# A change to a kernel

A Trainium2 kernel in Tile for eight cores. Each change is traced through the code before it is run; then its result is given, and at the end why.

## The inputs

From the reference program:

~~~python
D_MODEL = 1024
BATCH = 1
SEQ = 1024
DEPTH = 2
CHUNK = 64
HEAD_DIM = 64
A_Q_HEADS = 8
A_KV_HEADS = 2
A_WINDOW = 128
A_WINDOW_CHUNKS = A_WINDOW // CHUNK
B_HEADS = 8
SB_BLOCK = 128
C_HEADS = 16
C_LEFT_CHUNKS = 8
C_REL_CLIP = 256
C_REL_SIZE = (CHUNK - 1) + C_REL_CLIP + 1
T5_BUCKETS = 32
T5_MAX_DIST = 128
N_GROUPS = 4
EXPERTS_PER_GROUP = 8
N_EXPERTS = N_GROUPS * EXPERTS_PER_GROUP
D_EXPERT = 512
MOE_TOP_K = 2
MOE_BLOCK = 128
DEEPNORM_ALPHA = (2 * DEPTH) ** 0.25
DEEPNORM_BETA = (8 * DEPTH) ** -0.25
LN_EPS = 1e-5
NEG_INF = -1e30
N_EVEN = (DEPTH + 1) // 2
N_ODD = DEPTH // 2
A_Q_W = A_Q_HEADS * HEAD_DIM
A_KV_W = A_KV_HEADS * HEAD_DIM
B_W = B_HEADS * HEAD_DIM
AB_SPLIT_SIZES = (A_Q_W, A_KV_W, A_KV_W, B_W, B_W, B_W)
AB_IN = sum(AB_SPLIT_SIZES)
AB_OUT = A_Q_W + B_W
C_W = C_HEADS * HEAD_DIM
kernel_name = "hybrid_swa_stickbreak_chunkattn_hmoe"
_drawn_inputs = setup_float32
def setup_float32(seed: int = 0) -> dict:
    key = jax.random.key(0)
    ks = jax.random.split(key, 18)
    f32 = jnp.float32
    nrm = lambda k, shape, sc: jax.random.normal(k, shape, f32) * sc
    return {
        "x": nrm(ks[0], (BATCH, SEQ, D_MODEL), 1.0),
        "ab_w_in": nrm(ks[1], (N_EVEN, D_MODEL, AB_IN), D_MODEL ** -0.5),
        "ab_w_out": nrm(ks[2], (N_EVEN, AB_OUT, D_MODEL), AB_OUT ** -0.5 * DEEPNORM_BETA),
        "ab_sinks": nrm(ks[3], (N_EVEN, A_Q_HEADS), 0.5),
        "t5_bias": nrm(ks[4], (T5_BUCKETS, A_Q_HEADS), 0.5),
        "c_w_in": nrm(ks[5], (N_ODD, D_MODEL, 3 * C_W), D_MODEL ** -0.5),
        "c_w_out": nrm(ks[6], (N_ODD, C_W, D_MODEL), C_W ** -0.5 * DEEPNORM_BETA),
        "c_rel_bias": nrm(ks[7], (N_ODD, C_HEADS, C_REL_SIZE), 0.5),
        "ln_gain": 1.0 + nrm(ks[8], (DEPTH, 2, D_MODEL), 0.02),
        "ln_bias": nrm(ks[9], (DEPTH, 2, D_MODEL), 0.02),
        "moe_w_group": nrm(ks[10], (DEPTH, D_MODEL, N_GROUPS), D_MODEL ** -0.5),
        "moe_b_group": nrm(ks[11], (DEPTH, N_GROUPS), 0.01),
        "moe_w_router": nrm(ks[12], (DEPTH, N_GROUPS, D_MODEL, EXPERTS_PER_GROUP), D_MODEL ** -0.5),
        "moe_b_router": nrm(ks[13], (DEPTH, N_GROUPS, EXPERTS_PER_GROUP), 0.01),
        "moe_w_gate": nrm(ks[14], (DEPTH, N_EXPERTS, D_MODEL, D_EXPERT), D_MODEL ** -0.5),
        "moe_w_up": nrm(ks[15], (DEPTH, N_EXPERTS, D_MODEL, D_EXPERT), D_MODEL ** -0.5),
        "moe_w_down": nrm(ks[16], (DEPTH, N_EXPERTS, D_EXPERT, D_MODEL), D_EXPERT ** -0.5 * DEEPNORM_BETA),
    }
def setup_float32(seed=0):
    import zlib
    import numpy as np
    out = dict(_drawn_inputs(seed))
    spreads = {}
    factors = {'ab_sinks': 25.416,
     'c_rel_bias': 2.957,
     'moe_b_group': 17.033,
     'moe_b_router': 7.258,
     't5_bias': 2.956}
    for name, (base, spread) in spreads.items():
        noise = np.random.default_rng([zlib.crc32(name.encode()), seed]).standard_normal(out[name].shape)
        drawn = base * np.exp(spread * noise) if base else spread * noise
        out[name] = jnp.asarray(drawn.astype(out[name].dtype))
    for name, factor in factors.items():
        out[name] = (out[name] * factor).astype(out[name].dtype)
    return out
def setup_inputs():
    return {k: jnp.asarray(v).astype(jnp.bfloat16) for k, v in setup_float32(0).items()}
~~~

## The kernel

This version passes the check below. Parts that the changes do not touch are left out, as marked.

~~~python
import numpy as np
import ml_dtypes
import concourse.bass as bass
import concourse.tile as tile
from concourse import mybir
from concourse.kernels.custom_comms.mesh import (
    tile_mesh_allgather_device,
    tile_mesh_alltoall_device,
    tile_mesh_einops_device,
)
ACT = mybir.ActivationFunctionType
ALU = mybir.AluOpType
AX = mybir.AxisListType
BF = mybir.dt.bfloat16
F32 = mybir.dt.float32
F16 = mybir.dt.float16
U32 = mybir.dt.uint32
RG = [list(range(8))]
NEG = -1e30
ALPHA = float((2 * 2) ** 0.25)
EPS = 1e-5
IA = 1.0 / ALPHA
C = 24
NE = 4
M = NE * C
def input_shard_spec():
    every = ("core_a", "core_b", "hbm")
    return {
        "moe_w_gate": (None, every, None, None),
        "moe_w_up": (None, every, None, None),
        "moe_w_down": (None, every, None, None),
    }
def _t5_bucket(rel):
    nb, max_exact = 16, 8
    ret = np.where(rel > 0, nb, 0)
    n = np.abs(rel)
    nf = np.maximum(n, 1).astype(np.float32)
    large = max_exact + (
        np.log(nf / np.float32(max_exact)) / np.float32(np.log(128 / max_exact)) * np.float32(nb - max_exact)
    ).astype(np.int32)
    large = np.minimum(large, nb - 1)
    return ret + np.where(n < max_exact, n, large)
def _constants():
    p = np.arange(128)
    ident = np.eye(128)
    tri = -(p[:, None] >= p[None, :]).astype(np.float32)
    nones = -np.ones((128, 128))
    upper = (p[:, None] < p[None, :]).astype(np.float32)
    anti = (p[:, None] + p[None, :] == 127).astype(np.float32)
    onehot = np.zeros((128, 384))
    r = np.arange(383)
    onehot[_t5_bucket(r - 255), r] = 1.0
    return np.concatenate([ident, tri, nones, upper, anti, onehot], axis=1).astype(ml_dtypes.bfloat16)
def kernel(tc, ins, outs):
    nc = tc.nc
    pid = nc.partition_id()
    x_in, out = ins["x"], outs[0]
    ctx = []
    def enter(guard):
        obj = guard.__enter__()
        ctx.append(guard)
        return obj
    const = enter(tc.sbuf_pool(name="const", bufs=1))
    wpool = enter(tc.sbuf_pool(name="wpool", bufs=2))
    pools = [wpool, wpool]
    keep = enter(tc.sbuf_pool(name="keep", bufs=1))
    psum1 = enter(tc.psum_pool(name="psum1", bufs=2))
    wide = [None]
    def open_wide(name):
        wide[0] = tc.psum_pool(name=name, bufs=1)
        return wide[0].__enter__()
    def close_wide():
        wide[0].__exit__(None, None, None)
    psum = [open_wide("wide0")]
    def pbank(shape, dtype=F32, name="pbank"):
        return psum1.tile(shape, dtype, name=name, tag="b1", bufs=2)
    def pbig(shape, dtype=F32, name="pbig"):
        return psum[0].tile(shape, dtype, name=name, tag="big", bufs=3)
    def after(inst, *others):
        for o in others:
            tc.add_manual_dep(
                inst.ins,
                o.ins.name,
                mybir.DependencyInfo(mybir.DependencyClass.Sync, mybir.DependencyReason.DATA),
                reason="bulk loads behind the small ones",
            )
    def act_set(name, pin=True):
        ins_ = nc.scalar.preload_act_table_set(name)
        if pin:
            tc.keep_in_program_order(ins_)
        return ins_
    act_set("softplus")
    flip = [0]
    fence = []
    def evac(dst, src, scale=None):
        flip[0] ^= 1
        if flip[0]:
            if scale is None:
                nc.vector.tensor_copy(dst, src)
            else:
                nc.vector.tensor_scalar_mul(dst, src, scale)
        elif scale is None:
            nc.scalar.copy(dst, src)
        else:
            nc.scalar.mul(dst, src, scale)
    cst = const.tile([128, 1024], BF, name="cst")
    nc.sync.dma_start(out=cst[:], in_=nc.inline_tensor(_constants(), name="cst_table")[:, :])
    ident, tri, nones, upper, anti = (cst[:, i * 128 : (i + 1) * 128] for i in range(5))
    oh5 = cst[0:32, 640 : 640 + 383]
    dram = enter(tc.tile_pool(name="dram", bufs=1, space=bass.MemoryType.DRAM))
    ph0 = tc.sbuf_pool(name="ph0", bufs=1)
    p0 = ph0.__enter__()
    wo = p0.tile([128, 8, 1024], BF, name="wo")
    qkvt = [p0.tile([128, 1024], BF, name=n) for n in ("qT", "kT")] + [p0.tile([128, 8, 128], BF, name="v")]
    yT = p0.tile([128, 1024], BF, name="yT")
    outer0 = p0
    ph0a = tc.sbuf_pool(name="ph0a", bufs=1)
    p0 = ph0a.__enter__()
    xT = p0.tile([128, 8, 1024], BF, name="xT")
    wqk = p0.tile([128, 8, 384], BF, name="wqk")
    ph0x = tc.sbuf_pool(name="ph0x", bufs=1)
    p0 = ph0x.__enter__()
    xin = p0.tile([128, 8, 1024], BF, name="xin")
    w_ab = ins["ab_w_in"][0].rearrange("(t p) n -> p t n", p=128)
    kvh = pid // 4
    def load_x(lo, hi):
        for t in range(lo, hi):
            nc.sync.dma_start(out=xin[:, t, :], in_=x_in[0, t * 128 : (t + 1) * 128, :])
    def load_wab(*cols):
        for dst, src in cols:
            nc.sync.dma_start(out=wqk[:, :, dst : dst + 64], in_=w_ab[:, :, bass.ds(src, 64)])
    load_x(0, 4)
    load_wab((0, pid * 64), (64, pid * 64 + 768), (128, kvh * 64 + 512), (192, pid * 64 + 1280))
    load_x(4, 8)
    load_wab((256, kvh * 64 + 640), (320, pid * 64 + 1792))
    xown = const.tile([128, 1024], BF, name="xown")
    nc.sync.dma_start(out=xown[:], in_=x_in[0, bass.ds(pid * 128, 128), :])
    sink = const.tile([128, 1], BF, name="sink")
    nc.gpsimd.dma_start(out=sink[:], in_=ins["ab_sinks"][0:1, bass.ds(pid, 1)].partition_broadcast(128))
    t5c = const.tile([32, 1], BF, name="t5c")
    nc.gpsimd.dma_start(out=t5c[:], in_=ins["t5_bias"][:, bass.ds(pid, 1)])
    rel = const.tile([128, 2, 3], BF, name="rel")
    for h in range(2):
        for kt in range(3):
            n = 128 if kt < 2 else 64
            nc.gpsimd.dma_start(
                out=rel[0:n, h, kt : kt + 1],
                in_=ins["c_rel_bias"][0, bass.ds(pid * 2 + h, 1), kt * 128 : kt * 128 + n].rearrange("o n -> n o"),
            )
    wr = const.tile([128, 2, 8, 40], BF, name="wr")
    rb = const.tile([1, 2, 40], BF, name="rb")
    ones1 = const.tile([1, 128], BF, name="ones1")
    nc.vector.memset(ones1[:], 1.0)
    nc.vector.memset(wr[:, :, :, 4:8], 0.0)
    nc.vector.memset(rb[:, :, 4:8], NEG)
    for l in range(2):
        nc.sync.dma_start(out=wr[:, l, :, 0:4], in_=ins["moe_w_group"][l].rearrange("(t p) g -> p t g", p=128))
        for g in range(4):
            nc.sync.dma_start(
                out=wr[:, l, :, 8 + 8 * g : 16 + 8 * g],
                in_=ins["moe_w_router"][l, g].rearrange("(t p) e -> p t e", p=128),
            )
        nc.sync.dma_start(out=rb[:, l, 0:4], in_=ins["moe_b_group"][l : l + 1, :])
        nc.sync.dma_start(out=rb[:, l, 8:40], in_=ins["moe_b_router"][l : l + 1].rearrange("o g e -> o (g e)"))
    w1 = const.tile([128, 8, 384], BF, name="w1")
    w_c = ins["c_w_in"][0].rearrange("(t p) n -> p t n", p=128)
    nhalf = const.tile([128, 1], F32, name="nhalf")
    nc.vector.memset(nhalf[:], -0.5)
    iota = const.tile([128, 8 * M], F16, name="iota")
    nc.gpsimd.iota(iota[:], pattern=[[1, 8 * M]], base=0, channel_multiplier=0, allow_small_or_imprecise_dtypes=True)
    lnt = {}
    def load_ln(l, *behind):
        for nm in ("ln_gain", "ln_bias"):
            lnt[nm] = keep.tile([128, 2, 1024], BF, name=nm)
            dma = nc.sync.dma_start(
                out=lnt[nm][:].rearrange("p k n -> p (k n)"),
                in_=ins[nm][l : l + 1].rearrange("o k n -> o (k n)").partition_broadcast(128),
            )
            after(dma, *behind)
    load_ln(0)
    def load_weights(l, experts, *behind):
        tiles = []
        for e in experts:
            g = pools[e // 2].tile([128, 8, 512], BF, name="wg", tag="wg")
            u = pools[e // 2].tile([128, 8, 512], BF, name="wu", tag="wu")
            d = pools[e // 2].tile([128, 4, 1024], BF, name="wd", tag="wd")
            for dst, nm in ((g, "moe_w_gate"), (u, "moe_w_up"), (d, "moe_w_down")):
                dma = nc.sync.dma_start(out=dst[:], in_=ins[nm][l, e].rearrange("(t p) f -> p t f", p=128))
                after(dma, *behind)
            tiles.append((g, u, d))
        return tiles
    def toeplitz(name, vec, width, n):
        buf = dram.tile([128, width], BF, name=name + "_d")
        nc.sync.dma_start(out=buf[:], in_=vec)
        res = const.tile([128, n], BF, name=name)
        b = buf[:]
        src = bass.AP(b.tensor, b.offset + 127, [[width - 1, 128], [1, n]])
        fence.append(nc.sync.dma_start(out=res[:], in_=src))
        return res
    qdone = [None]
    def project_qk(tiles, w, h, rhs_of, which=(0, 1)):
        for i, dst in [(k, tiles[k]) for k in which]:
            ps = pbank([128, 512])
            for d in range(8):
                nc.tensor.matmul(
                    ps[:], lhsT=w[:, d, i * 128 : (i + 1) * 128], rhs=rhs_of(d, h), start=d == 0, stop=d == 7
                )
            if i == 0:
                qdone[0] = nc.scalar.mul(dst[:, h * 512 : (h + 1) * 512], ps[:], 0.125)
            else:
                nc.vector.tensor_copy(dst[:, h * 512 : (h + 1) * 512], ps[:])
    def project_v(tiles, w, lhs_of):
        for t2 in range(2):
            ps = pbank([128, 4, 128])
            for t in range(4):
                for d in range(8):
                    nc.tensor.matmul(
                        ps[:, t, :], lhsT=lhs_of(d, t2 * 4 + t), rhs=w[:, d, 256:384], start=d == 0, stop=d == 7
                    )
            evac(tiles[2][:, t2 * 4 : t2 * 4 + 4, :], ps[:])
    def transpose_x(t2):
        pt = pbig([128, 2, 8, 128], BF, name="pt")
        for t in range(2):
            for d in range(8):
                nc.tensor.transpose(pt[:, t, d, :], xin[:, 2 * t2 + t, d * 128 : (d + 1) * 128], ident)
        for t in range(2):
            o = (2 * t2 + t) * 128
            evac(xT[:, :, o : o + 128], pt[:, t])
    def bias_a():
        t5b = const.tile([32, 128], BF, name="t5b")
        nc.vector.tensor_copy(t5b[:], t5c[:].to_broadcast([32, 128]))
        pv = pbank([128, 383])
        nc.tensor.matmul(pv[:], lhsT=t5b[:], rhs=oh5, start=True, stop=True)
        vec5 = p0.tile([128, 383], BF, name="vec5")
        nc.vector.tensor_copy(vec5[:], pv[:])
        biasA = toeplitz("biasA", vec5[:], 383, 256)
        nc.gpsimd.memset(biasA[0:64, 0:64], NEG)
        nc.gpsimd.memset(biasA[0:64, 192:256], NEG)
        nc.gpsimd.memset(biasA[64:128, 0:128], NEG)
        negt = const.tile([128, 128], BF, name="negt")
        nc.vector.memset(negt[:], NEG)
        return biasA, negt
    biasC = []
    def bias_c():
        for h in range(2):
            vecc = keep.tile([128, 767], BF, name=f"vecc{h}")
            pv2 = pbank([128, 320])
            for kt in range(3):
                n = 128 if kt < 2 else 64
                relb = keep.tile([128, 128], BF, name=f"relb{h}{kt}")
                nc.vector.tensor_copy(relb[0:n, :], rel[0:n, h, kt : kt + 1].to_broadcast([n, 128]))
                r0 = 702 - 128 * kt - (n - 1) - 383
                nc.tensor.matmul(
                    pv2[:, r0 : r0 + n], lhsT=relb[0:n, :], rhs=anti[0:n, 128 - n : 128], start=True, stop=True
                )
            nc.vector.tensor_copy(vecc[:, 383:703], pv2[:])
            nc.vector.tensor_copy(vecc[:, 0:383], vecc[:, 383:384].to_broadcast([128, 383]))
            nc.vector.memset(vecc[:, 703:767], 0.0)
            bc = toeplitz(f"biasC{h}", vecc[:], 767, 640)
            nc.gpsimd.memset(bc[0:64, 576:640], NEG)
            nc.gpsimd.memset(bc[64:128, 0:64], NEG)
            biasC.append(bc)
    x_cols = lambda d, h: xT[:, d, h * 512 : (h + 1) * 512]
    v = qkvt[2]
    vps = []
    def v_tile(t):
        if t % 4 == 0:
            vps.append(pbank([128, 4, 128], name="vps"))
        for d in range(8):
            nc.tensor.matmul(
# ... lines 271 to 276 left out
        if t % 4 == 3:
            nc.vector.tensor_copy(v[:, t - 3 : t + 1, :], vps[-1][:])
    with tc.manual_schedule(engines={mybir.EngineType.PE, mybir.EngineType.DVE, mybir.EngineType.Activation}):
        transpose_x(0)
        transpose_x(1)
# ... lines 282 to 290 left out
    for k in range(2):
        dma = nc.sync.dma_start(
            out=wo[64 * k : 64 * k + 64, :, :],
            in_=ins["ab_w_out"][0, 512 * k : 512 * k + 512, :].rearrange("(r p) n -> p r n", p=64),
        )
        after(dma, *fence)
    weights = load_weights(0, (0, 1), *fence)
    ph0x.__exit__(None, None, None)
    ph0b = tc.sbuf_pool(name="ph0b", bufs=1)
    p0 = ph0b.__enter__()
    def scores_b(kb, between=()):
        W = 1024 - 128 * kb
# ... lines 303 to 322 left out
    def b_softplus(kb):
        W, z, pieces = scores_b(kb)
        s = p0.tile([128, W], BF, name=f"sp{kb}")
        nc.scalar.activation(s[:], z[:, 0:W], ACT.Softplus)
        nc.gpsimd.tensor_tensor(s[:, 0:128], s[:, 0:128], upper, op=ALU.mult)
        sp[kb] = s
        if kb < 7:
            tail = p0.tile([128, W - 128], BF, name=f"tail{kb}")
            if kb < 6:
                nc.vector.tensor_add(tail[:, 128:], sp[kb + 1][:, 128:], tails[kb + 1][:])
            nc.vector.tensor_copy(tail[:, 0:128], sp[kb + 1][:, 0:128])
            tails[kb] = tail
    def b_weights(kb, i2=None):
        if i2 is None:
            W, z, pieces = scores_b(kb)
        else:
            ps = pbank([128, 2, 256], name="psA")
            W, z, pieces = scores_b(kb, [lambda j=j: a_scores(ps, 2 * i2 + j, j) for j in range(2)])
            a_softmax(ps, i2)
        for a, n in pieces:
            nc.tensor.matmul(
                z[:, a : a + n], lhsT=tri, rhs=sp[kb][:, a : a + n], start=False, stop=kb == 7, skip_group_check=True
            )
        for a, n in pieces:
            lo = max(a, 128)
            if lo < a + n:
                nc.tensor.matmul(
                    z[:, lo : a + n],
                    lhsT=nones,
                    rhs=tails[kb][:, lo - 128 : a + n - 128],
                    start=False,
                    stop=True,
                    skip_group_check=True,
                )
        w = p0.tile([128, W], BF, name=f"wB{kb}")
        nc.scalar.activation(w[:], z[:, 0:W], ACT.Exp)
        nc.vector.tensor_tensor(w[:, 0:128], w[:, 0:128], upper, op=ALU.mult)
        wB[kb] = w
    pob = []
    def b_values_start():
        for h in range(2):
            pob.append(pbank([128, 512], name=f"pob{h}"))
    def b_values(kb):
        base = kb * 128
        for h in range(2):
            lo, hi = max(base, h * 512), (h + 1) * 512
            if lo < hi:
                nc.tensor.matmul(
                    pob[h][64:128, lo - h * 512 : 512],
                    lhsT=v[:, kb, 64:128],
                    rhs=wB[kb][:, lo - base : hi - base],
                    start=kb == 4 * h + 3,
                    stop=kb == 0,
                    skip_group_check=True,
                )
    sinkf = const.tile([128, 1], F32, name="sinkf")
    nc.vector.tensor_copy(sinkf[:], sink[:])
    mx = p0.tile([128, 8], F32, name="mx")
    nmx = p0.tile([128, 8], F32, name="nmx")
    sums = p0.tile([128, 8], F32, name="sums")
    esk = p0.tile([128, 8], F32, name="esk")
    pA = p0.tile([128, 8, 256], BF, name="pA")
    def a_scores(ps, i, j):
        lo = 0 if i else 128
        nc.tensor.matmul(
            ps[:, j, lo:256],
            lhsT=qT[0:64, i * 128 : (i + 1) * 128],
            rhs=kT[0:64, (i - 1) * 128 + lo : (i + 1) * 128],
            start=j == 0,
            stop=False,
            skip_group_check=True,
        )
    def a_softmax(ps, i2):
        for j in range(2):
            i = 2 * i2 + j
            if i == 0:
                nc.tensor.matmul(ps[:, j, 0:128], lhsT=ident, rhs=negt[:], start=False, stop=True, skip_group_check=True)
            lo = 0 if i else 128
            nc.tensor.matmul(
                ps[:, j, lo:256], lhsT=ident, rhs=biasA[:, lo:256], start=False, stop=True, skip_group_check=True
            )
        s2 = slice(2 * i2, 2 * i2 + 2)
        nc.vector.reduce_max(out=mx[:, s2], in_=ps[:], axis=AX.X)
        nc.vector.tensor_scalar(nmx[:, s2], mx[:, s2], sinkf[:], -1.0, op0=ALU.max, op1=ALU.mult)
        for j in range(2):
            i = 2 * i2 + j
            nc.scalar.activation(
                pA[:, i, :], ps[:, j, :], ACT.Exp, bias=nmx[:, i : i + 1], scale=1.0, accum_out=sums[:, i : i + 1]
            )
        nc.scalar.activation(esk[:, s2], nmx[:, s2], ACT.Exp, bias=sinkf[:], scale=1.0)
        nc.vector.tensor_add(sums[:, s2], sums[:, s2], esk[:, s2])
        nc.vector.reciprocal(sums[:, s2], sums[:, s2])
# ... lines 415 to 417 left out
    def a_transpose(i4):
        pt = pbank([128, 4, 2, 128], BF, name="ptA")
        for j in range(4):
            i = 4 * i4 + j
            for k in range(2):
                nc.tensor.transpose(pt[:, j, k, :], pA[:, i, k * 128 : (k + 1) * 128], ident)
        ptS = p0.tile([128, 4, 2, 128], BF, name="ptS", tag="ptS", bufs=2)
        nc.vector.tensor_copy(ptS[:], pt[:])
        return ptS
    def a_values(i4, ptS):
        po = pbank([128, 512], name="poA")
        for j in range(4):
            i = 4 * i4 + j
            dst = po[0:64, j * 128 : (j + 1) * 128]
            if i > 0:
                nc.tensor.matmul(dst, lhsT=v[:, i - 1, 0:64], rhs=ptS[:, j, 0, :], start=True, stop=False)
            nc.tensor.matmul(dst, lhsT=v[:, i, 0:64], rhs=ptS[:, j, 1, :], start=i == 0, stop=True)
        nc.vector.tensor_scalar_mul(yT[0:64, i4 * 512 : (i4 + 1) * 512], po[0:64, :], IA)
    with tc.manual_schedule(engines={mybir.EngineType.PE, mybir.EngineType.Activation}):
# ... lines 437 to 468 left out
    def a2a_and_project(y, wo_tile, resid):
        yR = keep.tile([128, 8, 128], BF, name="yR")
# ... lines 471 to 483 left out
    def layer_norm(mix, li):
        gain, shift = lnt["ln_gain"][:, li % 2, :], lnt["ln_bias"][:, li % 2, :]
        stats = keep.tile([128, 2, 6], F32, name="ln_st")
        for h in range(2):
            nc.vector.bn_stats(stats[:, h, :], mix[h][:])
        mv = keep.tile([128, 2], F32, name="ln_mv")
        nc.vector.bn_aggr(mv[:], stats[:])
        rstd = keep.tile([128, 1], F32, name="ln_rs")
        nc.vector.tensor_scalar_add(rstd[:], mv[:, 1:2], EPS / (ALPHA * ALPHA))
        nc.gpsimd.tensor_tensor(rstd[:], rstd[:], nhalf[:], op=ALU.pow)
        tmp = keep.tile([128, 1024], F32, name="ln_t")
        yb = keep.tile([128, 1024], BF, name="ln_b", bufs=2)
        for h in range(2):
            c = slice(h * 512, (h + 1) * 512)
            nc.vector.scalar_tensor_tensor(
                tmp[:, c], mix[h][:], mv[:, 0:1], gain[:, c], op0=ALU.subtract, op1=ALU.mult
            )
        for h in range(2):
            c = slice(h * 512, (h + 1) * 512)
            nc.vector.scalar_tensor_tensor(yb[:, c], tmp[:, c], rstd[:], shift[:, c], op0=ALU.mult, op1=ALU.add)
        return yb
    def transpose_tokens(pool, yb, name):
        yt = pool.tile([128, 8, 128], BF, name=name)
        for h in range(2):
            pt = pbank([128, 4, 128], BF, name="ptT")
            for d in range(4):
                o = (4 * h + d) * 128
                nc.tensor.transpose(pt[:, d, :], yb[:, o : o + 128], ident)
            if h == 0:
                nc.scalar.copy(yt[:, 0:4, :], pt[:])
            else:
                nc.vector.tensor_copy(yt[:, 4:8, :], pt[:])
        return yt
    iota8k = const.tile([128, 32], F32, name="iota8k")
    nc.vector.tensor_scalar(iota8k[:], iota[:, 0:32], float(C), None, op0=ALU.mult)
    def moe(pool, l, xb, wts):
        xt = transpose_tokens(pool, xb, "x1T")
        pl = pbank([128, 40])
        nc.tensor.matmul(pl[:], lhsT=ones1[:], rhs=rb[:, l, :], start=True, stop=False)
        for d in range(8):
            nc.tensor.matmul(pl[:], lhsT=xt[:, d, :], rhs=wr[:, l, d, :], start=False, stop=d == 7)
        g8 = pool.tile([128, 8], F32, name="g8")
        nc.vector.max(g8[:], pl[:, 0:8])
        g4 = pool.tile([128, 4], F32, name="g4")
        nc.scalar.copy(g4[:], pl[:, 0:4])
        pen = pool.tile([128, 4], F32, name="pen")
        nc.vector.tensor_scalar(pen[:], pl[:, 0:4], g8[:, 0:1], NEG, op0=ALU.is_lt, op1=ALU.mult)
        em = pool.tile([128, 4, 8], F32, name="em")
        nc.vector.tensor_add(
            em[:], pl[:, 8:40].rearrange("p (g e) -> p g e", g=4), pen[:].unsqueeze(2).to_broadcast([128, 4, 8])
        )
        emf = em[:].rearrange("p g e -> p (g e)")
        t8 = pool.tile([128, 8], F32, name="t8")
        ti = pool.tile([128, 8], U32, name="ti")
        nc.vector.max(t8[:], emf)
        E = pool.tile([128, 32], BF, name="E")
        nc.vector.tensor_scalar(E[:], emf, t8[:, 1:2], None, op0=ALU.is_ge)
        nc.vector.max_index(ti[:], t8[:], emf)
        pp = pbank([128, 32])
        nc.tensor.matmul(pp[:], lhsT=upper, rhs=E[:], start=True, stop=True)
        idx = pool.tile([128, 2], F32, name="idx")
        nc.vector.tensor_copy(idx[:], ti[:, 0:2])
        V = pool.tile([128, 32], F32, name="V")
        V2 = pool.tile([128, 32], F32, name="V2")
        nc.vector.scalar_tensor_tensor(V2[:], pp[:], 0.0, iota8k[:], op0=ALU.add, op1=ALU.add)
        nc.vector.tensor_scalar(V[:], pp[:], float(C), 8192.0, op0=ALU.is_ge, op1=ALU.mult)
        nc.vector.tensor_add(V[:], V[:], V2[:])
        slot = pool.tile([128, 2], F32, name="slot")
        junk = pool.tile([128, 2, 32], F32, name="junk")
        for k in range(2):
            nc.vector.scalar_tensor_tensor(
                junk[:, k], iota[:, 0:32], idx[:, k : k + 1], V[:], op0=ALU.is_equal, op1=ALU.mult,
                accum_out=slot[:, k : k + 1],
            )
        P = pool.tile([128, 8 * M], BF, name="P")
        P2 = pool.tile([128, 8 * M], BF, name="P2")
        nc.vector.tensor_scalar(P[:], iota[:], slot[:, 0:1], None, op0=ALU.is_equal)
        nc.vector.tensor_scalar(P2[:], iota[:], slot[:, 1:2], None, op0=ALU.is_equal)
        Ps = pool.tile([128, 8 * M], BF, name="Ps")
        nc.vector.tensor_add(Ps[:], P[:], P2[:])
        xs = pool.tile([128, 8, 8, M], BF, name="xs")
        for d in range(8):
            pg = pbig([128, 1024], name="pg")
            for a, n in ((0, 512), (512, 8 * M - 512)):
                nc.tensor.matmul(
                    pg[:, a : a + n], lhsT=xb[:, d * 128 : (d + 1) * 128], rhs=Ps[:, a : a + n], start=True, stop=True
                )
            evac(xs[:, :, d, :], pg[:, 0 : 8 * M].rearrange("p (s m) -> p s m", s=8))
        xr = pool.tile([128, 8, 8 * M], BF, name="xr")
        tile_mesh_alltoall_device(tc, xr[:], xs[:].rearrange("p s d m -> p s (d m)"), replica_groups=RG)
        xr4 = xr[:].rearrange("p s (d e c) -> p d e s c", d=8, e=NE)
        ngm = pool.tile([128, 2], F32, name="ngm")
        nc.vector.tensor_scalar_mul(ngm[:, 0:1], g8[:, 0:1], -1.0)
        nc.vector.tensor_scalar_mul(ngm[:, 1:2], t8[:, 0:1], -1.0)
        gs = pool.tile([128, 1], F32, name="gs")
        ge = pool.tile([128, 4], F32, name="ge")
        nc.scalar.activation(ge[:], g4[:], ACT.Exp, bias=ngm[:, 0:1], scale=1.0, accum_out=gs[:])
        e1 = pool.tile([128, 1], F32, name="e1")
        nc.scalar.activation(e1[:], t8[:, 1:2], ACT.Exp, bias=ngm[:, 1:2], scale=1.0)
        act_set("silu_and_others")
        wts2 = pool.tile([128, 2], F32, name="wts2")
        den = pool.tile([128, 1], F32, name="den")
        nc.vector.tensor_scalar(den[:], e1[:], 1.0, gs[:], op0=ALU.add, op1=ALU.mult)
        nc.vector.reciprocal(den[:], den[:])
        nc.vector.tensor_scalar_mul(wts2[:, 0:1], den[:], IA)
        nc.vector.tensor_mul(wts2[:, 1:2], wts2[:, 0:1], e1[:])
        Pw = pool.tile([128, 8 * M], BF, name="Pw")
        nc.vector.tensor_scalar(Pw[:], P[:], wts2[:, 0:1], None, op0=ALU.mult)
        nc.vector.tensor_scalar(P2[:], P2[:], wts2[:, 1:2], None, op0=ALU.mult)
        nc.vector.tensor_add(Pw[:], Pw[:], P2[:])
        PT = pool.tile([M, 8, 128], BF, name="PT")
        pt = pbank([128, 8, 128], BF, name="ptP")
        for s in range(8):
            nc.tensor.transpose(pt[0:M, s, :], Pw[:, s * M : (s + 1) * M], ident)
        evac(PT[:], pt[0:M, :, :])
        rec = pool.tile([M, 8, 1024], BF, name="rec")
        for e in range(NE):
            g, u, dn = wts[e]
            hT = pool.tile([128, 4, 8 * C], BF, name="hT", tag="hT", bufs=2)
            for m2 in range(2):
                pgu = pbig([128, 2, 512], name="pgu")
                pgt, put = (
                    pgu[:, k, 0 : 16 * C].rearrange("p (m s c) -> p m s c", m=2, s=8) for k in range(2)
                )
                for ps, wt in ((pgt, g), (put, u)):
                    for mm in range(2):
                        m = 2 * m2 + mm
                        for d in range(8):
                            gate = nc.tensor.matmul(
                                ps[:, mm],
                                lhsT=wt[:, d, m * 128 : (m + 1) * 128],
                                rhs=xr4[:, d, e],
                                start=d == 0,
                                stop=d == 7,
                            )
                if e == 0 and m2 == 0:
                    wts.extend(load_weights(l, (3,), gate))
                    if l == 0:
                        for i in range(3):
                            src = w_c[:, :, bass.ds(pid * 128 + 1024 * i, 128)]
                            after(nc.sync.dma_start(out=w1[:, :, i * 128 : (i + 1) * 128], in_=src), gate)
                sg = pool.tile([128, 2, 8, C], BF, name="sg", tag="sg", bufs=2)
                nc.scalar.activation(sg[:], pgt, ACT.Silu)
                for lo, n in ((0, 16), (16, 8)):
                    for mm in range(2):
                        nc.vector.tensor_mul(
                            hT[:, 2 * m2 + mm, 8 * lo : 8 * (lo + n)].rearrange("p (s k) -> p s k", s=8),
                            sg[:, mm, :, lo : lo + n],
                            put[:, mm, :, lo : lo + n],
                        )
            for lo, n in ((0, 16), (16, 8)):
                po = pbig([128, 1024], name="po")
                rows = 8 * n
                for h in range(2):
                    for m in range(4):
                        nc.tensor.matmul(
                            po[0:rows, h * 512 : (h + 1) * 512],
                            lhsT=hT[:, m, 8 * lo : 8 * (lo + n)],
                            rhs=dn[:, m, h * 512 : (h + 1) * 512],
                            start=m == 0,
                            stop=m == 3,
                        )
                ob = pool.tile([rows, 1024], BF, name=f"ob{lo}", tag=f"ob{lo}", bufs=2)
                nc.vector.tensor_copy(ob[:, 0:512], po[0:rows, 0:512])
                nc.scalar.copy(ob[:, 512:1024], po[0:rows, 512:1024])
                tile_mesh_einops_device(
                    tc,
                    rec[e * C + lo : e * C + lo + n, :, :],
                    ob[:],
                    rearrange="R (S k) d -> S k R d",
                    sizes={"S": 8},
                    replica_groups=RG,
                )
        act_set("exp_and_others")
        mix = []
        for h in range(2):
            m = pbank([128, 512], name="mix")
            cols = slice(h * 512, (h + 1) * 512)
            nc.tensor.matmul(m[:], lhsT=ident, rhs=xb[:, cols], start=True, stop=False)
            for s in range(8):
                nc.tensor.matmul(m[:], lhsT=PT[:, s, :], rhs=rec[:, s, cols], start=False, stop=s == 7)
            mix.append(m)
        return mix
    acc = a2a_and_project(yT, wo, xown)
    bias_c()
    ph0b.__exit__(None, None, None)
    ph0a.__exit__(None, None, None)
    ph0.__exit__(None, None, None)
    pools[1] = enter(tc.sbuf_pool(name="wpool2", bufs=2))
    weights.extend(load_weights(0, (2,), projected[0]))
    x1b = layer_norm(acc, 0)
    with tc.sbuf_pool(name="moe0", bufs=1) as mp:
        acc = moe(mp, 0, x1b, weights)
    x2b = layer_norm(acc, 1)
    with tc.sbuf_pool(name="ph1", bufs=1) as p1:
        x2T = transpose_tokens(p1, x2b, "x2T")
        xall = p1.tile([128, 8, 8, 128], BF, name="xall")
        gather = tile_mesh_allgather_device(
# ... lines 682 to 684 left out
            "R p f -> S p R f",
            replica_groups=RG,
        )
        tiles1 = [p1.tile([128, 1024], BF, name=n) for n in ("qT1", "kT1")] + [p1.tile([128, 8, 128], BF, name="v1")]
        cols1 = lambda d, h: xall[:, 4 * h : 4 * h + 4, d, :]
        project_qk(tiles1, w1, 0, cols1)
        project_qk(tiles1, w1, 1, cols1)
        project_v(tiles1, w1, lambda d, t: xall[:, t, d, :])
        qT, kT, v = tiles1
        wo1 = p1.tile([128, 8, 1024], BF, name="wo1")
        dma = nc.sync.dma_start(out=wo1[:], in_=ins["c_w_out"][0].rearrange("(r p) n -> p r n", p=128))
        after(dma, qdone[0])
        load_ln(1, qdone[0])
        weights = load_weights(1, (0, 1), qdone[0])
        yT1 = p1.tile([128, 1024], BF, name="yT1")
        ytok = p1.tile([128, 8, 128], BF, name="ytok")
        state = {}
        qz = p1.tile([128, 1024], BF, name="qz")
        nc.vector.memset(qz[0:64, :], 0.0)
        nc.gpsimd.tensor_copy(qz[64:128, :], qT[64:128, :])
        def c_scores(i):
            nk = min(i, 4) + 1
            W, k0, t0 = 128 * nk, 128 * (5 - nk), i - nk + 1
            ps = psum[0].tile([128, 1536], F32, name="psC", tag="pair", bufs=2)
# ... lines 709 to 736 left out
            nm = p1.tile([128, 2], F32, name="nm", tag="nm", bufs=4)
            sm = p1.tile([128, 2], F32, name="sm", tag="sm", bufs=4)
            pbs = []
            for h in range(2):
                sl = slice(base[h], base[h] + W)
                nc.vector.reduce_max(out=nm[:, h : h + 1], in_=ps[:, sl], axis=AX.X, negate=True)
                pb = p1.tile([128, 640], BF, name="pb", tag="pb", bufs=6)
# ... lines 744 to 748 left out
        def c_transpose(i, h):
# ... lines 750 to 757 left out
            pts = p1.tile([128, 5, 128], BF, name="pts", tag="pts", bufs=4)
# ... lines 759 to 780 left out
        psum[0] = open_wide("wide1")
        with tc.manual_schedule(engines={mybir.EngineType.PE}):
# ... lines 783 to 792 left out
        psum[0] = open_wide("wide2")
        acc = a2a_and_project(yT1, wo1, x2b)
# ... lines 795 to 797 left out
        acc = moe(mp, 1, x3b, weights)
    x4b = layer_norm(acc, 3)
    with tc.sbuf_pool(name="fin", bufs=1) as fp:
        fin = fp.tile([128, 8, 1024], BF, name="fin")
# ... lines 802 to 808 left out
~~~

## The check

Each version is built for the chip and then run in the instruction-level simulator with its race detector on. The run must end, and the outputs must be finite and agree with the reference within bounds. A version can fail by a data race, a semaphore race, a deadlock, NaN or inf, wrong values, a read of memory that it has not written, or a refusal by the build. The simulator fills memory that was never written with NaN and refuses most reads of bytes that still belong to an earlier tile. Tile gives a tile its slot at its first write; tiles of one tag take their slots in the order in which the code first writes them, while other ready work may be reordered; a deadlock over slots is found when the kernel is built.

## Change 1, to the kernel above

~~~diff
--- before.py
+++ after.py
@@ -107,6 +107,8 @@
     nc.sync.dma_start(out=cst[:], in_=nc.inline_tensor(_constants(), name="cst_table")[:, :])
     ident, tri, nones, upper, anti = (cst[:, i * 128 : (i + 1) * 128] for i in range(5))
     oh5 = cst[0:32, 640 : 640 + 383]
+    zero = const.tile([128, 128], BF, name="zero")
+    nc.vector.memset(zero[:], 0.0)
     dram = enter(tc.tile_pool(name="dram", bufs=1, space=bass.MemoryType.DRAM))
     ph0 = tc.sbuf_pool(name="ph0", bufs=1)
     p0 = ph0.__enter__()
@@ -147,6 +149,10 @@
                 out=rel[0:n, h, kt : kt + 1],
                 in_=ins["c_rel_bias"][0, bass.ds(pid * 2 + h, 1), kt * 128 : kt * 128 + n].rearrange("o n -> n o"),
             )
+    t5b = const.tile([32, 128], BF, name="t5b")
+    nc.gpsimd.tensor_copy(t5b[:], t5c[:].to_broadcast([32, 128]))
+    sinkf = const.tile([128, 1], F32, name="sinkf")
+    nc.gpsimd.tensor_copy(sinkf[:], sink[:])
     wr = const.tile([128, 2, 8, 40], BF, name="wr")
     rb = const.tile([1, 2, 40], BF, name="rb")
     ones1 = const.tile([1, 128], BF, name="ones1")
@@ -227,8 +233,6 @@
             o = (2 * t2 + t) * 128
             evac(xT[:, :, o : o + 128], pt[:, t])
     def bias_a():
-        t5b = const.tile([32, 128], BF, name="t5b")
-        nc.vector.tensor_copy(t5b[:], t5c[:].to_broadcast([32, 128]))
         pv = pbank([128, 383])
         nc.tensor.matmul(pv[:], lhsT=t5b[:], rhs=oh5, start=True, stop=True)
         vec5 = p0.tile([128, 383], BF, name="vec5")
@@ -248,7 +252,7 @@
             for kt in range(3):
                 n = 128 if kt < 2 else 64
                 relb = keep.tile([128, 128], BF, name=f"relb{h}{kt}")
-                nc.vector.tensor_copy(relb[0:n, :], rel[0:n, h, kt : kt + 1].to_broadcast([n, 128]))
+                nc.gpsimd.tensor_copy(relb[0:n, :], rel[0:n, h, kt : kt + 1].to_broadcast([n, 128]))
                 r0 = 702 - 128 * kt - (n - 1) - 383
                 nc.tensor.matmul(
                     pv2[:, r0 : r0 + n], lhsT=relb[0:n, :], rhs=anti[0:n, 128 - n : 128], start=True, stop=True
@@ -375,8 +379,6 @@
                     stop=kb == 0,
                     skip_group_check=True,
                 )
-    sinkf = const.tile([128, 1], F32, name="sinkf")
-    nc.vector.tensor_copy(sinkf[:], sink[:])
     mx = p0.tile([128, 8], F32, name="mx")
     nmx = p0.tile([128, 8], F32, name="nmx")
     sums = p0.tile([128, 8], F32, name="sums")
@@ -539,14 +541,15 @@
         E = pool.tile([128, 32], BF, name="E")
         nc.vector.tensor_scalar(E[:], emf, t8[:, 1:2], None, op0=ALU.is_ge)
         nc.vector.max_index(ti[:], t8[:], emf)
-        pp = pbank([128, 32])
-        nc.tensor.matmul(pp[:], lhsT=upper, rhs=E[:], start=True, stop=True)
+        pp = pbank([128, 64])
+        nc.tensor.matmul(pp[:, 32:64], lhsT=nones, rhs=E[:], start=True, stop=True, skip_group_check=True)
+        nc.tensor.matmul(pp[:, 0:32], lhsT=upper, rhs=E[:], start=True, stop=True, skip_group_check=True)
         idx = pool.tile([128, 2], F32, name="idx")
         nc.vector.tensor_copy(idx[:], ti[:, 0:2])
         V = pool.tile([128, 32], F32, name="V")
         V2 = pool.tile([128, 32], F32, name="V2")
-        nc.vector.scalar_tensor_tensor(V2[:], pp[:], 0.0, iota8k[:], op0=ALU.add, op1=ALU.add)
-        nc.vector.tensor_scalar(V[:], pp[:], float(C), 8192.0, op0=ALU.is_ge, op1=ALU.mult)
+        nc.vector.scalar_tensor_tensor(V2[:], pp[:, 0:32], 0.0, iota8k[:], op0=ALU.add, op1=ALU.add)
+        nc.vector.tensor_scalar(V[:], pp[:, 0:32], float(C), 8192.0, op0=ALU.is_ge, op1=ALU.mult)
         nc.vector.tensor_add(V[:], V[:], V2[:])
         slot = pool.tile([128, 2], F32, name="slot")
         junk = pool.tile([128, 2, 32], F32, name="junk")
@@ -559,6 +562,10 @@
         P2 = pool.tile([128, 8 * M], BF, name="P2")
         nc.vector.tensor_scalar(P[:], iota[:], slot[:, 0:1], None, op0=ALU.is_equal)
         nc.vector.tensor_scalar(P2[:], iota[:], slot[:, 1:2], None, op0=ALU.is_equal)
+        cnt = pool.tile([16, 8, NE], BF, name="cnt")
+        nc.scalar.mul(cnt[:], pp[0:16, 32:64].rearrange("p (s e) -> p s e", s=8), -1.0)
+        cnr = pool.tile([16, 8, NE], BF, name="cnr")
+        tile_mesh_alltoall_device(tc, cnr[:], cnt[:], replica_groups=RG)
         Ps = pool.tile([128, 8 * M], BF, name="Ps")
         nc.vector.tensor_add(Ps[:], P[:], P2[:])
         xs = pool.tile([128, 8, 8, M], BF, name="xs")
@@ -597,63 +604,108 @@
             nc.tensor.transpose(pt[0:M, s, :], Pw[:, s * M : (s + 1) * M], ident)
         evac(PT[:], pt[0:M, :, :])
         rec = pool.tile([M, 8, 1024], BF, name="rec")
+        most = pool.tile([1, NE], F32, name="most")
+        nc.vector.reduce_max(out=most[:], in_=cnr[0:1].rearrange("p s e -> p e s"), axis=AX.X)
+        rows_i = pool.tile([1, NE], mybir.dt.int32, name="rows_i")
+        nc.vector.tensor_scalar(rows_i[:], most[:], float(C), 1.0, op0=ALU.min, op1=ALU.max)
+        hTs = {}
+        def gate_up(e, m2):
+            g, u, dn = wts[e]
+            if m2 == 0:
+                hTs[e] = pool.tile([128, 4, 8 * C], BF, name="hT", tag="hT", bufs=2)
+            hT = hTs[e]
+            pgu = pbig([128, 2, 512], name="pgu")
+            pgt, put = (pgu[:, k, 0 : 16 * C].rearrange("p (m s c) -> p m s c", m=2, s=8) for k in range(2))
+            for ps, wt in ((pgt, g), (put, u)):
+                for mm in range(2):
+                    m = 2 * m2 + mm
+                    for d in range(8):
+                        gate = nc.tensor.matmul(
+                            ps[:, mm].shape_from_register(nc.tensor.shape_register(2 * e)),
+                            lhsT=wt[:, d, m * 128 : (m + 1) * 128],
+                            rhs=xr4[:, d, e].shape_from_register(nc.tensor.shape_register(2 * e + 1)),
+                            start=d == 0,
+                            stop=d == 7,
+                        )
+            if e == 0 and m2 == 0:
+                wts.extend(load_weights(l, (3,), gate))
+                if l == 0:
+                    for i in range(3):
+                        src = w_c[:, :, bass.ds(pid * 128 + 1024 * i, 128)]
+                        after(nc.sync.dma_start(out=w1[:, :, i * 128 : (i + 1) * 128], in_=src), gate)
+            sg = pool.tile([128, 2, 8, C], BF, name="sg", tag="sg", bufs=2)
+            nc.scalar.activation(sg[:], pgt, ACT.Silu)
+            for lo, n in ((0, 16), (16, 8)):
+                for mm in range(2):
+                    nc.vector.tensor_mul(
+                        hT[:, 2 * m2 + mm, 8 * lo : 8 * (lo + n)].rearrange("p (s k) -> p s k", s=8),
+                        sg[:, mm, :, lo : lo + n],
+                        put[:, mm, :, lo : lo + n],
+                    )
+        def send(e, lo, n, ob):
+            tile_mesh_einops_device(
+                tc,
+                rec[e * C + lo : e * C + lo + n, :, :],
+                ob[:],
+                rearrange="R (S k) d -> S k R d",
+                sizes={"S": 8},
+                replica_groups=RG,
+            )
+        def down(e):
+            dn, hT = wts[e][2], hTs[e]
+            po = pbig([128, 1024], name="po")
+            for h in range(2):
+                for m in range(4):
+                    nc.tensor.matmul(
+                        po[:, h * 512 : (h + 1) * 512],
+                        lhsT=hT[:, m, 0:128],
+                        rhs=dn[:, m, h * 512 : (h + 1) * 512],
+                        start=m == 0,
+                        stop=m == 3,
+                    )
+            ob = pool.tile([128, 1024], BF, name="ob", tag="ob", bufs=2)
+            nc.vector.tensor_copy(ob[:, 0:512], po[:, 0:512])
+            nc.scalar.copy(ob[:, 512:1024], po[:, 512:1024])
+            send(e, 0, 16, ob)
+            po2 = pbank([128, 512], name="po2")
+            for m in range(4):
+                for h in range(2):
+                    nc.tensor.matmul(
+                        po2[64 * h : 64 * h + 64, :],
+                        lhsT=hT[:, m, 128:192],
+                        rhs=dn[:, m, h * 512 : (h + 1) * 512],
+                        start=m == 0,
+                        stop=m == 3,
+                        skip_group_check=True,
+                    )
+            ob2 = pool.tile([64, 1024], BF, name="ob2", tag="ob2", bufs=2)
+            nc.vector.tensor_copy(ob2[:, 0:512], po2[0:64, :])
+            nc.scalar.copy(ob2[:, 512:1024], po2[64:128, :])
+            send(e, 16, 8, ob2)
+        n_e = []
         for e in range(NE):
-            g, u, dn = wts[e]
-            hT = pool.tile([128, 4, 8 * C], BF, name="hT", tag="hT", bufs=2)
-            for m2 in range(2):
-                pgu = pbig([128, 2, 512], name="pgu")
-                pgt, put = (
-                    pgu[:, k, 0 : 16 * C].rearrange("p (m s c) -> p m s c", m=2, s=8) for k in range(2)
-                )
-                for ps, wt in ((pgt, g), (put, u)):
-                    for mm in range(2):
-                        m = 2 * m2 + mm
-                        for d in range(8):
-                            gate = nc.tensor.matmul(
-                                ps[:, mm],
-                                lhsT=wt[:, d, m * 128 : (m + 1) * 128],
-                                rhs=xr4[:, d, e],
-                                start=d == 0,
-                                stop=d == 7,
-                            )
-                if e == 0 and m2 == 0:
-                    wts.extend(load_weights(l, (3,), gate))
-                    if l == 0:
-                        for i in range(3):
-                            src = w_c[:, :, bass.ds(pid * 128 + 1024 * i, 128)]
-                            after(nc.sync.dma_start(out=w1[:, :, i * 128 : (i + 1) * 128], in_=src), gate)
-                sg = pool.tile([128, 2, 8, C], BF, name="sg", tag="sg", bufs=2)
-                nc.scalar.activation(sg[:], pgt, ACT.Silu)
-                for lo, n in ((0, 16), (16, 8)):
-                    for mm in range(2):
-                        nc.vector.tensor_mul(
-                            hT[:, 2 * m2 + mm, 8 * lo : 8 * (lo + n)].rearrange("p (s k) -> p s k", s=8),
-                            sg[:, mm, :, lo : lo + n],
-                            put[:, mm, :, lo : lo + n],
-                        )
-            for lo, n in ((0, 16), (16, 8)):
-                po = pbig([128, 1024], name="po")
-                rows = 8 * n
+            n_e.append(
+                nc.values_load(
+                    rows_i[0:1, e : e + 1], engines=[mybir.EngineType.PE], min_val=1, max_val=C,
+                    skip_runtime_bounds_check_because="clamped to 1..C just above",
+                )
+            )
+        with tc.manual_schedule(engines={mybir.EngineType.PE}):
+            for k in range(3):
+                pz = pbig([128, 1024], name="pz")
                 for h in range(2):
-                    for m in range(4):
-                        nc.tensor.matmul(
-                            po[0:rows, h * 512 : (h + 1) * 512],
-                            lhsT=hT[:, m, 8 * lo : 8 * (lo + n)],
-                            rhs=dn[:, m, h * 512 : (h + 1) * 512],
-                            start=m == 0,
-                            stop=m == 3,
-                        )
-                ob = pool.tile([rows, 1024], BF, name=f"ob{lo}", tag=f"ob{lo}", bufs=2)
-                nc.vector.tensor_copy(ob[:, 0:512], po[0:rows, 0:512])
-                nc.scalar.copy(ob[:, 512:1024], po[0:rows, 512:1024])
-                tile_mesh_einops_device(
-                    tc,
-                    rec[e * C + lo : e * C + lo + n, :, :],
-                    ob[:],
-                    rearrange="R (S k) d -> S k R d",
-                    sizes={"S": 8},
-                    replica_groups=RG,
-                )
+                    nc.tensor.matmul(pz[:, 512 * h : 512 * h + 512], lhsT=zero[:], rhs=cst[:, 0:512], start=True, stop=True)
+            for e in range(NE):
+                nc.tensor.move_shape(
+                    [nc.tensor.shape_register(2 * e), nc.tensor.shape_register(2 * e + 1)],
+                    [[(1, n_e[e]), (C, 8)], [(1, n_e[e]), (8 * M, 8)]],
+                )
+            for e in range(NE):
+                gate_up(e, 0)
+                if e:
+                    down(e - 1)
+                gate_up(e, 1)
+            down(NE - 1)
         act_set("exp_and_others")
         mix = []
         for h in range(2):
~~~

### Trace

1. Hunks in order.
 - `zero`: a [128,128] BF constant, cleared on VectorE.
 - `t5b`, `sinkf`: moved up and copied on GpSimd; the old VectorE copies go.
 - `relb`: copied on GpSimd instead of VectorE.
 - `pp`: 32 to 64 columns, with a second matmul; readers take `pp[:, 0:32]`.
 - `cnt`, `cnr` [16,8,4] BF: an extra alltoall.
 - `most`, `rows_i`: per-expert row count, clamped to 1..24.
 - `gate_up`: the matmuls take their shapes from PE shape registers 2e and 2e+1.
 - `down`: `po` in "big", `po2` in "b1", `ob`/`ob2` with two buffers each.
 - `values_load`, three `pz` tiles in "big", `move_shape`, and a PE manual schedule.

2. Moved copies. `t5c` and `sink` are filled by GpSimd-issued DMAs printed just above the new copies, and Tile generates the waits. `bias_a` reads the outer `t5b`; `sinkf` exists before `a_softmax` uses it. All operands are in SBUF, so GpSimd may take them. `relb[0:n]` has its writer before its matmul. These close by name and by order.

3. `pp`. Does the second `start=True` destroy columns 32:64? Both groups share one bank. The Trainium skill's PSUM page says the first-matmul flag clears written-bits and leaves data. The first group is a single matmul, already finished, so nothing accumulates into it later. `nones` transposed times E gives minus the count on every partition; `nc.scalar.mul(..., -1.0)` gives the count. Counts are at most 128 and exact in BF. ScalarE and VectorE both read this bank; Tile serializes a same-bank pair.

4. Counts. Column index is the expert 0..31, split as `(s e)` with e of size 4: destination s=0 takes experts 0..3, s=7 takes 28..31. The payload uses the same division: slot = 24·expert + position, and 96 slots per destination. After the alltoall, `cnr[0, s, e]` is source s's count for local expert e. `reduce_max` over s gives the largest; min 24, max 1. Every occupied slot has position below that value, so no live token is dropped. The inner body of the collective helper is not printed; the shapes match its other use in form.

5. Shapes. `ps[:, mm]` is [128, 8, 24] with steps 24 and 1; the register gives (1,n),(C=24,8). `xr4[:, d, e]` steps 768 over s and 1 over c; the register gives (1,n),(8M=768,8). Same number of elements on each side. For n=10: 80 columns of 192 are written. For n=24 all of them. Register e is set before the first `gate_up`, from `n_e` on PE.

6. Weights and slots. Experts 0,1 use `wpool`, 2,3 use `wpool2`, two buffers per tag, so loading expert 3 behind `gate` needs no slot that is still wanted. `hT`: e=0 and e=1 hold the two slots; `down(0)` precedes `gate_up(2,0)` in PE order, `down(2)` follows `gate_up(3,0)`. No cycle. "big" in order: pz, pz, pz, pgu(0,0), pgu(0,1), pgu(1,0), po(0), pgu(1,1); each is released by its evacuation before the third successor. `po2` uses "b1" with two slots, after `pp` and `ptP`, before the two `mix` tiles. No waiting circle.

7. `down`. `po2[0:64]` and `po2[64:128]` interleave their groups in one bank. The zero region is bank by quadrant, and the halves use quadrants 0,1 and 2,3, so neither start clears the other. The contraction is 128 rows, the output 64 partitions at start 0 or 64. `ob2` takes both halves; its 64 rows are (s,k) with 8·8=64, as the send expects. SBUF use for ob/ob2 equals the former ob0/ob16 pair, 8 KiB; other growth is small.

8. Partial writes. `nc.scalar.activation(sg[:], pgt, ACT.Silu)` reads all 384 columns of the gate bank, and the multiplies read all 384 of `put`. Who writes positions n..23 of each source's 24? Not the matmuls of this `pgu`, when n<24. A first matmul with start clears bits only. `pz` wrote zeros there, and that is the sole provision for NaN: bank columns 256..383 of the second bank of a slot were not written by `pg`, which stops at column 768.

9. Would the leftover be harmless as numbers? The first three `pgu` see zeros. Later ones see old gate, up or `po` values, all finite. Garbage goes into `hT` columns of empty positions, then into empty rows of `ob` and `rec`. `PT` has zero at those rows, so finite garbage adds nothing. NaN and wrong values therefore do not arise here.

10. Is the read permitted, though? `pz` is a separate tile: `pz = pbig([128, 1024], name="pz")`, while `pgu = pbig([128, 2, 512], name="pgu")` is a new tile in the recycled slot. The check refuses most reads of bytes that still belong to an earlier tile. With n=10, positions 10..23 were last written under `pz`, and nothing under `pgu` writes them. The zeros supply a finite value, but not a write by the reading tile. With 1024 tokens, 2 choices and 32 experts, a source sends about 8 tokens per expert on average; the largest of eight sources is commonly well under 24, so n<24 is expected for some expert at least. On that reading the first `Silu` of an expert with n<24 is refused, on every schedule.

11. Doubt on step 10: whether the simulator books a register-shaped write by its actual extent or by the static [8,24] extent is not printed. If it books the static one, the reads are accepted and step 9 makes them harmless. The legality of eight shape registers and of `move_shape` is likewise not shown; the Trainium skill does not say.

12. Weighing. Slots, counts, shapes, groups and names all check. The riskiest access is the full-width read of `pgt` and `put` after a partial write, with zeros placed under another tile. It is met at the first `gate_up` with n<24. The forecast is that the run stops there with a refused read of bytes left by an earlier tile; a pass remains quite possible if ownership follows the static extent.

Verdict before the run: it reads memory that it has not written, or goes out of bounds (chance of passing: 47 in 100).

### Result

The version read memory that it had not written, or went out of bounds.

~~~text
concourse.bass_interp.WorkerFailure: Worker process crashed during simulation: 1 (exit code 1), 2 (exit code 1), 3 (exit code 1), 4 (exit code 1), 5 (exit code 1), 6 (exit code 1), 7 (exit code 1), 8 (exit code 1)
Worker 1 raised RuntimeError: Attempt to read data for psum tensor pgu_972 (id: 58) accessed memory that's potentially conflicting with
- pg_866 (line 78, id: 53)
(The other workers' errors are in this exception's `raised`, and on stderr.)
~~~

## Trying a fix

A read through `pgu_972` (id 58) met bytes that still belong to `pg_866` (id 53). Step 10 found the access: for n below 24 the register-shaped matmuls write only positions 0..n-1 of each source, while `Silu` and the multiplies read all 24. It expected `pz` as the last owner; the message names `pg`, whose write reached columns 0..767. So the zeros did not cover that slot. No `pz` is read, each is free after its own PE writes, and three tiles of one tag need not take three different slots; likely one slot served repeatedly. The shortened matmuls set this off. The repair writes all 384 read columns of each bank under every `pgu` itself, since `po` and later tiles also recycle the slots.

~~~diff
--- before.py
+++ after.py
@@ -616,4 +616,8 @@
             hT = hTs[e]
             pgu = pbig([128, 2, 512], name="pgu")
+            for k in range(2):
+                nc.tensor.matmul(
+                    pgu[:, k, 0 : 16 * C], lhsT=zero[:], rhs=cst[:, 0 : 16 * C], start=True, stop=True, skip_group_check=True
+                )
             pgt, put = (pgu[:, k, 0 : 16 * C].rearrange("p (m s c) -> p m s c", m=2, s=8) for k in range(2))
             for ps, wt in ((pgt, g), (put, u)):
@@ -692,8 +696,4 @@
             )
         with tc.manual_schedule(engines={mybir.EngineType.PE}):
-            for k in range(3):
-                pz = pbig([128, 1024], name="pz")
-                for h in range(2):
-                    nc.tensor.matmul(pz[:, 512 * h : 512 * h + 512], lhsT=zero[:], rhs=cst[:, 0:512], start=True, stop=True)
             for e in range(NE):
                 nc.tensor.move_shape(
~~~

Each `pgu` now gets 384 zeros in both banks under its own name before the shortened groups. Their starts clear written-bits, not data, so positions n..23 stay zero and occupied columns are overwritten. PE order is fixed by the manual schedule. The slot count falls by three short tiles and no new space is used. Remaining risks are faults the crash hid: the register shapes, the extra alltoall, and the 64-row `po2` halves. The named fault should close. Chance of passing: 80 in 100.

The patched version passed the check.

The run confirms that with each `pgu` zeroed under its own name the check passes; the patched version was not run on a chip. Which slots the `pz` tiles held stays unproven. The patch cures the fault. It gives up part of the shortening: 16 zero matmuls of 384 columns per layer replace the six of 512. "The slot count falls by three short tiles": the tiles fall by three, the slots stay at three.

## Why change 1 failed

The rule is printed in the check: the simulator refuses most reads of bytes that still belong to an earlier tile. A zero written under another tile does not count as a write by the tile that is read.

Before the change, the static matmuls wrote all 384 columns of each bank under the tile that `Silu` and the multiplies read.

On a chip the excess would go into empty positions, which `PT` multiplies by zero; that is harmless if finite. But `pg` stops at column 768 while `put` reads to 895, and the older contents there are not all printed, so harm is unclear; not run.

The trace in hindsight. The forecast was right. Steps 8 and 10 decided it: a partial register-shaped write, then a full-width read of a new tile. False:
- Step 6, "each is released by its evacuation": a `pz` has none, no instruction reads it.
- Step 8, "`pz` wrote zeros there", step 9, "The first three `pgu` see zeros", and step 10, "were last written under `pz`" and "The zeros supply a finite value": the owner named was a `pg`, so that slot was not zeroed.

The refused read settles step 11's main doubt: the static extent did not count as written. The build accepted the shape registers, and the patched version passed with them and with the extra alltoall, so step 4's counts were not low enough to spoil the outputs in that run; a count that is too high would pass as well, and the helper is not printed. Step 10's n below 24 rested on an average of 128·2/32 = 8. Step 9's "NaN and wrong values therefore do not arise here" rested on the zeros that did not reach that slot, so it is not shown for the failing version.

To carry over. When a matmul's shape is made to come from a register while its readers keep the full width, check that every byte they read was written before under the same tile. A zero fill under separate, readerless tiles of the tag neither counts as a write by the tile that is read nor is sure to reach every slot.
